# A change to a kernel

A Trainium2 kernel in raw Bass. Each change is traced through the code before it is run; then its result is given, and at the end why.

## The inputs

From the reference program:

~~~python
D_MODEL = 1024
BATCH = 1
SEQ = 256
DEPTH = 2
POOL_WINDOWS = (2, 4, 8, 16)
POOL_GROUP = 128
POOL_WIDTH = POOL_GROUP * len(POOL_WINDOWS)
ATTN_HEADS = 8
HEAD_DIM = 64
ATTN_WIDTH = ATTN_HEADS * HEAD_DIM
MOBA_BLOCK = 256
MOBA_TOPK = 3
Q_CHUNK = 64
RNN_BLOCKS = 10
RNN_BLOCK = 128
RNN_WIDTH = RNN_BLOCKS * RNN_BLOCK
RNN_CONV = 4
RG_C = 8.0
D_FF = 2816
FFN_CONV = 3
EPS = 1e-6
NEG_INF = -1e30
N_EVEN = (DEPTH + 1) // 2
N_ODD = DEPTH // 2
N_MIXERS = 2
N_SSD_LAYERS = (DEPTH + N_MIXERS - 1) // N_MIXERS
N_MLA_LAYERS = DEPTH // N_MIXERS
N_SUBLAYERS = 3
FFN_RES_WEIGHT = 0.5
NORM_EPS = 1e-6
SSD_EXPAND = 2
D_INNER = SSD_EXPAND * D_MODEL
SSD_HEAD_DIM = 64
SSD_HEADS = D_INNER // SSD_HEAD_DIM
SSD_GROUPS = 8
SSD_HEADS_PER_GROUP = SSD_HEADS // SSD_GROUPS
SSD_STATE = 128
SSD_CONV = 5
SSD_CHUNK = 128
SSD_CONV_CH = D_INNER + 2 * SSD_GROUPS * SSD_STATE
SSD_IN = D_INNER + SSD_CONV_CH + 2 * SSD_HEADS
SSD_NORM_GROUP = D_INNER // SSD_GROUPS
MLA_HEADS = 16
def setup_inputs(seed=0):
    out = dict(first_inputs(seed))
    for name, value in second_inputs(seed + 1).items():
        if name != "x":
            out[name + "_2"] = value
    return out
def setup_inputs(seed=0):
    import zlib
    import numpy as np
    out = dict(_drawn_inputs(seed))
    spreads = {}
    factors = {'pa_q_gain': 4.872,
     'pa_k_gain': 5.288,
     'rg_conv_b': 2.82,
     'rg_b_a': 8.0,
     'rg_b_x': 8.0,
     'ffn_conv_b': 4.939,
     'ssd_conv_b_2': 7.462,
     'ssd_d_2': 8.0,
     'ssd_norm_g_2': 3.054,
     'mla_q_norm_g_2': 8.0,
     'mla_kv_norm_g_2': 7.453,
     'mla_q_head_g_2': 8.0,
     'mla_k_head_g_2': 8.0}
    for name, (base, spread) in spreads.items():
        noise = np.random.default_rng([zlib.crc32(name.encode()), seed]).standard_normal(out[name].shape)
        drawn = base * np.exp(spread * noise) if base else spread * noise
        out[name] = jnp.asarray(drawn.astype(out[name].dtype))
    for name, factor in factors.items():
        out[name] = (out[name] * factor).astype(out[name].dtype)
    return out
~~~

## The kernel

This version passes the check below. Parts that the changes do not touch are left out, as marked.

~~~python
from contextlib import ExitStack
import numpy as np
import concourse.bass as bass
from concourse import mybir
F32 = mybir.dt.float32
F32R = mybir.dt.float32r
I32 = mybir.dt.int32
BF16 = mybir.dt.bfloat16
ALU = mybir.AluOpType
ACT = mybir.ActivationFunctionType
AX = mybir.AxisListType
P = 128
T = 256
D = 1024
KD = D // P
# ... lines 16 to 18 left out
RAW = 4
SPLIT = 2
HALF = SLAB // 2
RNN = 10
HEADS1, HD1 = 8, 64
SSD_H, SSD_G = 32, 8
MLA_H = 16
EPS = 1e-6
# ... lines 27 to 34 left out
N0, _n = {}, 0
for _name, _s in STAGES:
    N0[_name] = _n
# ... lines 38 to 59 left out
COL, _c = {}, 0
# ... lines 61 to 67 left out
    COL[_name] = _c
    _c += _s
NPAR = _c
CON, _c = {}, 0
# ... lines 72 to 74 left out
    CON[_name] = _c
    _c += _s
NCON = _c
# ... lines 78 to 93 left out
    def link(self, ins):
        self.wait(self.put(ins))
# ... lines 96 to 102 left out
def build(nc, x, slabs, par, con, tab, small, cvec, pos, wmod, out):
    with ExitStack() as ctx:
# ... lines 105 to 114 left out
        XH = sb("XH", [P, KD, T], F32R)
        XL = sb("XL", [P, KD, T], F32R)
        hh_at = (nc.sbuf_base + 31) // 32 * 32
        HH = sb("HH", [P, KF, T], F32R)
        hl_at = (nc.sbuf_base + 31) // 32 * 32
        HL = sb("HL", [P, KF, T], F32R)
        A1 = sb("A1", [P, 16, T])
        A2 = sb("A2", [P, 16, T])
        S = sb("S", [P, 4096])
        PAR = sb("PAR", [P, NPAR])
        CN = sb("CN", [P, NCON])
# ... lines 126 to 129 left out
        MOD = sb("MOD", [P, 2 * 72])
        MG = sb("MG", [P, 2 * 24])
        GT = sb("GT", [P, 2 * 24])
        R = sb("R", [P, 2 * T])
        c4 = sb("c4", [P, 4 * RNN])
        tiny = sb("tiny", [P, 256])
        zero = sb("zero", [1, P], BF16)
        CS = sb("CS", [P, T])
# ... lines 138 to 149 left out
        QH = over("QH", [P, MLA_H, T], F32, hh_at)
        KH = over("KH", [P, MLA_H, T], F32, hl_at)
        SW = A2[:, 0:12, :].rearrange("p a (b c) -> p (a b) c", c=P)
        INV = A2[:, 12:16, :]
        DIST = A1[:, 8:10, :].rearrange("p a t -> p (a t)")
        VT1 = A1[:, 10:14, :].rearrange("p (k a) t -> p k (a t)", k=2)
        VT2 = A2[:, 0:8, :].rearrange("p (k a) t -> p k (a t)", k=2)
        KPS, KR = A2[:, 8, :], A2[:, 9, :]
        PAD = 16
        UP = over("UP", [P, 3, 4, PAD + T], F32, hh_at)
        VRAW = over("VRAW", [P, 4, T], F32, hl_at)
        CAT1 = over("CAT1", [P, KD, T], F32, hl_at + 4 * T * 4)
        bank = [ctx.enter_context(nc.psum_tensor(f"bank{b}", [P, 512], F32)) for b in range(8)]
        names = """par_loaded late_loaded hi_ready lo_ready slab_used even_evacuated odd_evacuated
# ... lines 164 to 166 left out
            angle_ready table_ready decay_z decay_u decay_l c4_ready
            qk_squares qk_sum qk_var qk_norm v_kept v_turned vt_ready pooled pool_mixed pool_kept
            cat_hi scores_ready shift_ready exp_ready prob_ready turn_ready turned_ready
            head_ready head_kept
            ri_ready it_ready ix_ready rg_exp rg_arg rg_root
# ... lines 172 to 179 stand in the diff
        mod_loaded = [sem(f"mod_loaded{k}") for k in range(2)]
        evacuated = (q["even_evacuated"], q["odd_evacuated"])
        block = ctx.enter_context(nc.Block())
        def col(name, k=0, i=None, step=0):
            at = COL[name] + k
            return PAR[:, at:at + 1] if i is None else PAR[:, bass.ds(i * step + at, 1)]
        def col_span(name, w, k=0):
            return PAR[:, COL[name] + k:COL[name] + k + w]
        def con_mat(name, w=P):
            return CN[:, CON[name]:CON[name] + w]
        ident, ones = con_mat("ident"), con_mat("ones")
        def up_count(name, s):
            return evacuated[s % 2], (EV0, OD0)[s % 2][name] + s // 2 + 1
        @block.sync
        def _(sp):
            sp.dma_start(X[:], x).then_inc(q["par_loaded"], 16)
            sp.dma_start(CN[:], con).then_inc(q["par_loaded"], 16)
            sp.dma_start(PAR[:], par).then_inc(q["par_loaded"], 16)
            def load(k, n, i=None):
                sp.wait_ge(q["lo_ready"], plus(2 * (n - RAW + 1), i, 2 * RAW))
                src = slabs[n] if i is None else slabs[i * RAW + n]
                sp.dma_start(raw[:, k, :], src).then_inc(raw_loaded[k], 16)
# ... lines 202 to 214 left out
        def _(pe):
            mm = nc.tensor.matmul
# ... lines 217 to 269 left out
            def down_stage(stage, before=None):
                pe.wait_ge(q["h_ready"], HID[stage] + 1)
                for b in range(4, 8):
                    mm(bank[b][:, 0:2], zero[:, :], zero[:, 0:2], start=True, stop=False,
                       skip_group_check=True)
# ... lines 275 to 309 left out
            def attention(done, heads, query, key, value, pairs):
                def scores(h):
                    if h >= 2:
                        pe.wait_ge(q["exp_ready"], done + h - 1)
                    for j in range(2):
                        last = mm(bank[h % 2][:, j * T:(j + 1) * T], query(h, j), key(h),
                                  start=(j == 0), stop=(j == 1), skip_group_check=True)
                    last.then_inc(q["scores_ready"], 1)
                def turn(h):
                    pe.wait_ge(q["prob_ready"], done + h + 1)
                    if h >= 2:
                        pe.wait_ge(q["turned_ready"], done + h - 1)
                    for k in range(2):
                        for j in range(2):
                            at = (h % 2) * 512 + j * T + k * P
                            last = nc.tensor.transpose(bank[2 + h % 2][:, k * T + j * P:k * T + (j + 1) * P],
                                                       S[:, at:at + P], ident)
                    last.then_inc(q["turn_ready"], 1)
                def output(h):
                    pe.wait_ge(q["turned_ready"], done + h + 1)
                    pair, row = h // 2, h % 2 * 64
                    if row == 0 and pair >= 2:
                        pe.wait_ge(q["head_kept"], pairs + pair - 1)
                    for k in range(2):
                        at = 1024 + (h % 2) * 512 + k * T
                        last = mm(bank[4 + pair % 2][row:row + 64, 0:T], value(h, k),
                                  S[:, at:at + T], start=(k == 0), stop=(k == 1), skip_group_check=True)
                    last.then_inc(q["head_ready"], 1)
                scores(0)
                scores(1)
                for h in range(heads):
                    if h + 2 < heads:
                        scores(h + 2)
                    turn(h)
                    if h:
                        output(h - 1)
                output(heads - 1)
# ... lines 347 to 368 left out
            for g in range(4):
                last = mm(bank[6 + g // 2][:, g % 2 * T:(g % 2 + 1) * T], SW[:, g, :],
                          UP[:, 0, g, PAD:PAD + T], start=(g % 2 == 0), stop=(g % 2 == 1),
                          skip_group_check=True)
# ... lines 373 to 378 left out
            def gates(s):
# ... lines 380 to 383 left out
                mm(bank[4 + s % 2][:, 0:T], SW[:, 4 + s, :], S[:, at:at + T], start=True, stop=False,
                   skip_group_check=True)
# ... lines 386 to 404 left out
            def ssd_between(s):
# ... lines 406 to 410 left out
                if s == 22:
                    pe.wait_ge(q["exponents_ready"], 1)
                    pe.wait_ge(q["xs_turned"], 8)
                    for v in range(4):
                        src = S[0:64, 2048 + (v // 2) * T + v % 2 * P:2048 + (v // 2) * T + v % 2 * P + P]
# ... lines 416 to 453 left out
            for h in range(SSD_H):
# ... lines 455 to 464 left out
                for j in range(2):
                    last = mm(bank[6 + pair % 2][row:row + 64, 0:T], XST[:, j, pair, row:row + 64],
                              MT[:, h % 2, j, :], start=(j == 0), stop=(j == 1), skip_group_check=True)
                last.then_inc(q["y_ready"], 1)
            group_sums(SSD_G - 1, 6).then_inc(q["ysum_ready"], 1)
            def spread(g):
# ... lines 471 to 473 left out
                mm(bank[g % 4][:, 0:T], ones, A2[:, g, :], start=True, stop=True).then_inc(q["yspread_ready"], 1)
# ... lines 475 to 478 left out
            up_stage("g01_up", 8)
            down_stage("g01_down")
            norm()
            up_stage("g10_up", 9)
            down_stage("g10_down")
# ... lines 484 to 507 stand in the diff
                    if m % 2 == 0:
                        pe.wait_ge(q["lo_ready"], 2 * n + m // 2 + 1)
                        if s >= 2:
                            pe.wait_ge(q["mq_kept"], 2 * s + m // 2 - 3)
                    for kt in range(3):
                        last = three(bank[s % 2 * 2 + m // 2][:, m % 2 * T:(m % 2 + 1) * T], n, 4 * m + kt,
                                     XH[:, kt, :], XL[:, kt, :], start=(m % 2 == 0 and kt == 0))
                    if m == 1:
                        last.then_inc(q["first_queries"], 1)
                last.then_inc(q["slab_used"], 1)
                if s:
                    mq_sum(2 * s - 2)
                    mq_sum(2 * s - 1)
            mq_sum(6)
# ... lines 522 to 533 stand in the diff
                    if m % 4 == 0:
                        pe.wait_ge(q["lo_ready"], 2 * n + m // 4 + 1)
                    if m % 2 == 0:
# ... lines 537 to 559 stand in the diff
                      lambda h, j: QH[:, h, j * P:(j + 1) * P],
                      lambda h: KH[:, h, :],
                      lambda h, k: VT2[:, k, h * 64:(h + 1) * 64], HEADS1 // 2)
            up_stage("mla_out", 12)
            norm(6)
# ... lines 565 to 567 left out
        def _(act):
            f = nc.scalar.activation
            def split_hi(n, i=None):
# ... lines 571 to 575 left out
                for h in range(2):
                    at = slice(h * HALF, (h + 1) * HALF)
                    f(hi[:, n % SPLIT, at], raw[:, n % RAW, at], ACT.Copy).then_inc(q["hi_ready"], 1)
            def down_stage(stage, between={}):
                loops = SLABS[stage] // 4 if SLABS[stage] > 8 and not between else 0
                if loops:
                    with act.Fori(0, loops) as i:
                        for s in range(4):
                            split_hi(N0[stage] + s + 2, i)
# ... lines 585 to 589 left out
            def norm(stage, layer=0, shift=None, bank_of_sums=3, then=None):
# ... lines 591 to 593 left out
                for m, w in ((0, 2), (2, 2), (4, 2), (6, 1), (7, 1)):
                    if k:
                        act.wait_ge(q["resid_ready"], 8 * (k - 1) + m + w)
                    f(S[:, m * T:(m + w) * T], X[:, m:m + w, :].rearrange("p a t -> p (a t)"),
                      ACT.Square).then_inc(q["squares_ready"], w)
                act.wait_ge(q["sum_ready"], k + 1)
                f(tiny[:, 52:54], bank[bank_of_sums][:, 0:2], ACT.Sqrt, scale=1.0 / D,
                  bias=tiny[:, 59:60]).then_inc(q["norm_ready"], 1)
                split_hi(N0[stage] + 1)
                for kt in range(KD):
                    act.wait_ge(q["scaled_ready"], 8 * k + kt + 1)
                    if shift is None:
                        f(XH[:, kt, :], S[:, kt * T:(kt + 1) * T], ACT.Copy).then_inc(q["xh_ready"], 1)
                    else:
                        f(XH[:, kt, :], S[:, kt * T:(kt + 1) * T], ACT.Identity,
                          bias=MOD[:, 72 * layer + shift + kt:72 * layer + shift + kt + 1]).then_inc(q["xh_ready"], 1)
                if then is not None:
                    f(tiny[:, 61:62], tiny[:, 60:61], then)
            def conv_ffn(stage, layer):
                def pair(p, i=None):
                    b = p % 2
                    for side in range(2):
# ... lines 616 to 620 left out
                        for m in range(2):
                            k = 2 * p + m + 22 * side
                            last = f(S[:, b * 1024 + side * 512 + m * T:b * 1024 + side * 512 + (m + 1) * T],
                                     bank[n % 4][:, m * T:(m + 1) * T], ACT.Identity,
                                     scale=col(f"fconv{layer}", 88 + k, i, 4),
                                     bias=col(f"fconvb{layer}", k, i, 4))
# ... lines 627 to 637 left out
            def gated_ffn(stage):
                def pair(p, i=None):
                    b = p % 2
                    n = N0[stage] + 2 * p
# ... lines 642 to 645 left out
                    f(S[:, 2048 + b * 512:2560 + b * 512], bank[n % 4][:, :],
                      ACT.Silu).then_inc(evacuated[0], 1)
# ... lines 648 to 653 left out
                pair(10)
            def attention(done, heads, scale, scores, cat, pairs):
                def exps(h):
                    act.wait_ge(q["shift_ready"], done + h + 1)
                    if h >= 2:
# ... lines 659 to 665 stand in the diff
                def keep_pair(p):
                    act.wait_ge(q["head_ready"], done + 2 * p + 2)
                    f(cat(p), bank[4 + p % 2][:, 0:T], ACT.Copy).then_inc(q["head_kept"], 1)
                exps(0)
                for h in range(heads):
                    if h + 1 < heads:
                        exps(h + 1)
                    act.wait_ge(q["turn_ready"], done + h + 1)
                    if h >= 2:
                        act.wait_ge(q["head_ready"], done + h - 1)
                    at = 1024 + h % 2 * 512
                    f(S[:, at:at + 512], bank[2 + h % 2][:, :], ACT.Copy).then_inc(q["turned_ready"], 1)
                    if h % 2 and h >= 3:
                        keep_pair((h - 3) // 2)
                keep_pair(heads // 2 - 1)
            cats = [0]
            def cat_hi(cat):
                cats[0] += 1
                for k in range(4):
                    last = f(XH[:, 2 * k:2 * k + 2, :], cat[:, 2 * k:2 * k + 2, :], ACT.Copy)
# ... lines 686 to 692 left out
            for s in range(8):
                split_hi(s + 2)
                act.wait_ge(q["slab_used"], s + 1)
                if s < 2:
                    if s == 0:
                        act.wait_ge(q["pool_steps"], 1)
                    f(UP[:, 0, 2 * s:2 * s + 2, PAD:PAD + T],
                      bank[s % 4][:, :].rearrange("p (a t) -> p a t", a=2), ACT.Copy).then_inc(evacuated[s % 2], 1)
                elif s < 6:
                    f(S[:, (s - 2) * 512:(s - 1) * 512], bank[s % 4][:, :],
                      ACT.Square).then_inc(q["qk_squares"], 1)
                else:
                    f(VRAW[:, 2 * (s - 6):2 * (s - 5), :],
                      bank[s % 4][:, :].rearrange("p (a t) -> p a t", a=2), ACT.Copy).then_inc(evacuated[s % 2], 1)
                if 3 <= s <= 6:
                    at = 2048 + (s - 3) * 512
                    act.wait_ge(q["qk_var"], s - 2)
                    f(S[:, at:at + 512], S[:, at:at + 512], ACT.Sqrt).then_inc(q["qk_norm"], 1)
            act.wait_ge(q["v_turned"], 1)
# ... lines 712 to 718 stand in the diff
            for g in range(4):
                last = f(CAT1[:, g, :], bank[6 + g // 2][:, g % 2 * T:(g % 2 + 1) * T], ACT.Copy,
                         scale=col("pool_scale", g))
            last.then_inc(q["act_steps"], 1)
            act.wait_ge(q["act_steps"], 1)
            act.wait_ge(q["head_kept"], 4)
            cat_hi(CAT1)
            for s in range(3):
                split_hi(N0["pa_out"] + s + 2)
            norm("f0_up", bank_of_sums=6, then=ACT.Gelu_apprx_tanh)
            conv_ffn("f0_up", 0)
            def softplus_1():
                f(tiny[:, 20:30], col_span("lam", 10), ACT.Abs).then_inc(q["act_steps"], 1)
                act.wait_ge(q["act_steps"], 2)
                f(tiny[:, 20:30], tiny[:, 20:30], ACT.Exp, scale=-1.0).then_inc(q["decay_z"], 1)
                f(tiny[:, 50:51], col("a_log"), ACT.Exp).then_inc(q["decay_z"], 1)
            def softplus_2():
                act.wait_ge(q["decay_u"], 1)
                f(tiny[:, 40:50], tiny[:, 30:40], ACT.Ln).then_inc(q["decay_l"], 1)
            down_stage("f0_down", {3: softplus_1, 4: softplus_2})
            norm("rg_in", then=ACT.Gelu_apprx_tanh)
            def gate_tanhs(s):
                act.wait_ge(q["ri_ready"], s + 1)
                f(A1[:, s, :], bank[4 + s % 2][:, 0:T], ACT.Tanh, scale=0.5,
                  bias=c4[:, 2 * RNN + s:2 * RNN + s + 1])
                f(S[:, 512 + s % 2 * T:512 + (s % 2 + 1) * T], bank[4 + s % 2][:, T:2 * T], ACT.Tanh,
                  scale=0.5, bias=c4[:, 3 * RNN + s:3 * RNN + s + 1]).then_inc(q["it_ready"], 1)
            act.wait_ge(q["c4_ready"], 1)
            for s in range(RNN):
# ... lines 748 to 753 left out
                f(S[:, s % 2 * T:(s % 2 + 1) * T], bank[n % 4][:, T:2 * T], ACT.Identity,
                  scale=col("rconv", 30 + s), bias=col("rconvb", s)).then_inc(q["lin_ready"], 1)
# ... lines 756 to 759 left out
            for s in range(RNN):
                at = 1024 + s * T
                f(S[:, at:at + T], A1[:, s, :], ACT.Tanh, scale=c4[:, s:s + 1],
                  bias=c4[:, s:s + 1]).then_inc(q["act_steps"], 1)
                act.wait_ge(q["act_steps"], 2 + RNN + s + 1)
                f(A1[:, s, :], A1[:, s, :], ACT.Exp, scale=c4[:, RNN + s:RNN + s + 1],
                  bias=c4[:, RNN + s:RNN + s + 1]).then_inc(q["rg_exp"], 1)
            for s in range(RNN):
                at = 1024 + s * T
                act.wait_ge(q["rg_arg"], s + 1)
                f(S[:, at:at + T], S[:, at:at + T], ACT.Sqrt).then_inc(q["rg_root"], 1)
# ... lines 771 to 788 left out
            for s in range(25):
# ... lines 790 to 792 left out
                if s < 16:
                    if s >= 2:
                        act.wait_ge(q["silu_ready"], s - 1)
                    for m in range(2):
                        last = f(S[:, s % 2 * 512 + m * T:s % 2 * 512 + (m + 1) * T],
                                 bank[n % 4][:, m * T:(m + 1) * T], ACT.Identity,
                                 scale=col("sconv", 64 + 2 * s + m), bias=col("sconvb", 2 * s + m))
# ... lines 800 to 802 left out
                elif s == 16:
                    ssd_silu(15)
                    f(S[0:64, 2048:2304], bank[n % 4][0:64, 0:T], ACT.Identity,
                      bias=PAR[0:64, COL["dt_bias"]:COL["dt_bias"] + 1]).then_inc(evacuated[0], 1)
                else:
                    f(A1[:, 2 * (s - 17):2 * (s - 16), :],
                      bank[n % 4][:, :].rearrange("p (a t) -> p a t", a=2), ACT.Silu).then_inc(evacuated[s % 2], 1)
                if s == 17:
                    act.wait_ge(evacuated[0], EV0["ssd_in"] + 9)
                    f(S[0:64, 2304:2560], S[0:64, 2048:2304], ACT.Abs).then_inc(q["act_steps"], 1)
                    act.wait_ge(q["act_steps"], 2 + 2 * RNN + 1)
                    f(S[0:64, 2304:2560], S[0:64, 2304:2560], ACT.Exp, scale=-1.0).then_inc(q["dt_z"], 1)
# ... lines 815 to 818 left out
            def group_squares(g):
                act.wait_ge(q["yz_ready"], 2 * g + 2)
                f(S[:, g % 2 * 512:(g % 2 + 1) * 512].rearrange("p (a t) -> p a t", a=2),
                  A1[:, 2 * g:2 * g + 2, :], ACT.Square).then_inc(q["ysq_ready"], 1)
            for h in range(SSD_H):
# ... lines 824 to 830 left out
                f(E[:, 2:6:3, :], bank[b + 1][:, T:2 * T].rearrange("p (a t) -> p a t", a=2), ACT.Exp,
                  bias=cols[:, 3, 32 + h:33 + h]).then_inc(q["decay_made"], 1)
                act.wait_ge(q["decay_made"], h + 1)
                f(E[:, 1, :], E[:, 1, :], ACT.Copy, scale=cols[:, 0, h:h + 1])
                f(E[:, 2, :], E[:, 2, :], ACT.Copy, scale=cols[:, 1, 32 + h:33 + h]).then_inc(q["decay_ready"], 1)
# ... lines 836 to 838 left out
            f(tiny[:, 61:62], tiny[:, 60:61], ACT.Sqrt)
            act.wait_ge(q["ysum_kept"], 1)
            f(tiny[:, 80:96], tiny[:, 64:80], ACT.Sqrt, scale=1.0 / 256, bias=tiny[:, 59:60]).then_inc(q["yroot_ready"], 1)
            for g in range(SSD_G):
                act.wait_ge(q["yn_ready"], g + 1)
                f(HH[:, 2 * g:2 * g + 2, :], A1[:, 2 * g:2 * g + 2, :], ACT.Copy).then_inc(q["yh_ready"], 1)
# ... lines 845 to 850 left out
            gated_ffn("g10_up")
            down_stage("g10_down")
            norm("mla_in", 1, 24)
            for s in range(3):
                n = N0["mla_in"] + s
# ... lines 856 to 873 stand in the diff
                    split_hi(n + 2)
                    act.wait_ge(q["first_queries"], u // 2 + 1)
# ... lines 876 to 911 stand in the diff
            cat_hi(A1)
            for s in range(3):
                split_hi(N0["mla_out"] + s + 2)
            norm("g11_up", 1, 48, 6, ACT.Silu)
            gated_ffn("g11_up")
            down_stage("g11_down")
        @block.vector
        def _(dve):
            v = nc.vector
            step = Steps(dve, q["vec_steps"])
            stt = v.scalar_tensor_tensor
            def two(ap, a=2):
                return ap.rearrange("p (a t) -> p a t", a=a)
            def split_lo(n, i=None, halves=(0, 1)):
                if n >= NSLABS:
                    return
                for h in halves:
                    dve.wait_ge(q["hi_ready"], plus(2 * n + h + 1, i, 8))
                    at = slice(h * HALF, (h + 1) * HALF)
                    v.tensor_tensor(lo[:, n % SPLIT, at], raw[:, n % RAW, at],
                                    hi[:, n % SPLIT, at].bitcast(F32), ALU.subtract).then_inc(q["lo_ready"], 1)
# ... lines 933 to 950 left out
            def residual(stage, gate=None, more=True):
# ... lines 952 to 954 left out
                for k in range(4):
                    if k == 3 and more:
                        fold_squares(norms[0])
                    if stage in HID:
# ... lines 959 to 961 left out
                        else:
                            dve.wait_ge(q["slab_used"], N0[stage] + SLABS[stage])
# ... lines 964 to 1025 left out
            def hidden(buf, stage, p, i=None, made=None):
                at = 2 * p
                hh, hl = ((HH[:, at:at + 2, :], HL[:, at:at + 2, :]) if i is None else
# ... lines 1029 to 1032 left out
            def conv_ffn(stage, layer, gelus):
                def pair(p, i=None):
                    b = p % 2
                    for side in range(2):
# ... lines 1037 to 1052 left out
                        last.then_inc(evacuated[side], 1)
# ... lines 1054 to 1067 left out
            def gated_ffn(stage):
                def gated_pair(p, i=None):
                    b = p % 2
                    n = N0[stage] + 2 * p
                    split_lo(n + 2, i)
                    split_lo(n + 3, i)
# ... lines 1074 to 1081 left out
                    hh, hl = ((HH[:, at:at + 2, :], HL[:, at:at + 2, :]) if i is None else
                              (HH[:, bass.ds(i * 4 + at, 2), :], HL[:, bass.ds(i * 4 + at, 2), :]))
                    v.tensor_copy(hh, two(buf)).then_inc(evacuated[1], 1)
                    e, val = up_count(stage, 2 * p + 1)
                    dve.wait_ge(e, plus(val, i, 2))
                    v.tensor_tensor(hl, two(buf), hh.bitcast(F32), ALU.subtract).then_inc(q["h_ready"], 1)
                gated_pair(0)
                gated_pair(1)
                with dve.Fori(0, 4) as i:
                    step.enter(i, 2)
                    gated_pair(2, i)
# ... lines 1093 to 1099 stand in the diff
                        s = two(bank[h % 2][:, :])
                    else:
                        if h >= 2:
                            dve.wait_ge(q["turn_ready"], done + h - 1)
                        buf = S[:, h % 2 * 512:h % 2 * 512 + 512]
                        step.link(stt(out=buf, in0=DIST, scalar=slopes[h] / scale, in1=bank[h % 2][:, :],
                                      op0=ALU.mult, op1=ALU.add))
# ... lines 1107 to 1113 stand in the diff
                        maxima(h + 1)
                    t = tiny[:, h % 2 * 8:h % 2 * 8 + 8]
                    dve.wait_ge(q["exp_ready"], done + h + 1)
                    step.link(v.reciprocal(t[:, 6:8], t[:, 4:6]))
                    for j in range(2):
                        at = h % 2 * 512 + j * T
                        last = v.tensor_scalar(S[:, at:at + T], S[:, at:at + T], t[:, 6 + j:7 + j], None,
                                               ALU.mult)
                    last.then_inc(q["prob_ready"], 1)
            cats = [0]
            def cat_lo(cat):
                for k in range(4):
                    dve.wait_ge(q["cat_hi"], 4 * cats[0] + k + 1)
                    v.tensor_tensor(XL[:, 2 * k:2 * k + 2, :], cat[:, 2 * k:2 * k + 2, :],
                                    XH[:, 2 * k:2 * k + 2, :].bitcast(F32), ALU.subtract).then_inc(q["x_ready"], 2)
                cats[0] += 1
            def log1p_rest(z, u, lg, tmp, y, out_):
                step.link(v.tensor_scalar(tmp, u, 1.0, None, ALU.is_equal))
                step.link(stt(out=u, in0=u, scalar=-1.0, in1=tmp, op0=ALU.add, op1=ALU.add))
                step.link(v.reciprocal(u, u))
# ... lines 1134 to 1136 left out
                return stt(out=out_, in0=y, scalar=0.0, in1=lg, op0=ALU.max, op1=ALU.add)
# ... lines 1138 to 1143 left out
            v.tensor_copy(maskr[:, :], CN[:, CON["mask_f"]:CON["mask_f"] + 2 * P]).then_inc(q["identr_ready"], 1)
# ... lines 1145 to 1147 left out
            def head_norm(s):
                at = 2048 + (s - 2) * 512
                dve.wait_ge(q["qk_norm"], s - 1)
                stt(out=A1[:, 2 * (s - 2):2 * (s - 1), :], in0=two(bank[s][:, :] if s < 4 else bank[s - 4][:, :]),
                    scalar=col("q_gain" if s < 4 else "k_gain"), in1=two(S[:, at:at + 512]),
                    op0=ALU.mult, op1=ALU.mult).then_inc(evacuated[s % 2], 1)
            for s in range(8):
                split_lo(s + 2)
                if 3 <= s <= 6:
# ... lines 1157 to 1160 left out
                    v.reciprocal(S[:, at:at + 512], S[:, at:at + 512]).then_inc(q["qk_var"], 1)
# ... lines 1162 to 1245 left out
            for s in range(25):
                n = N0["ssd_in"] + s
                split_lo(n + 2)
                if s < 16:
                    dve.wait_ge(q["lin_ready"], LIN["ssd_in"] + s + 1)
                    marks = [0, 0]
                    for k, d in ((0, 2), (1, 1), (3, -1), (4, -2)):
                        for m in range(2):
                            base = s % 2 * 512 + m * T
                            src = bank[n % 4][:, m * T:(m + 1) * T]
                            if d > 0:
                                zt, src = S[:, base + d:base + T], src[:, 0:T - d]
                            else:
                                zt, src = S[:, base:base + T + d], src[:, -d:T]
# ... lines 1260 to 1293 left out
            def gate_y(pair):
# ... lines 1295 to 1300 left out
                v.tensor_tensor(A1[:, pair, :], A1[:, pair, :], t, ALU.mult).then_inc(q["yz_ready"], 1)
            for h in range(SSD_H):
# ... lines 1303 to 1317 left out
                v.tensor_tensor(MT[:, h % 2], E[:, 0:4, :].rearrange("p (j a) t -> p j (a t)", j=2),
                                two(bank[g % 2][:, :]), ALU.mult).then_inc(q["mt_ready"], 1)
# ... lines 1320 to 1323 left out
            v.tensor_copy(tiny[:, 78:80], bank[6][:, T:T + 2]).then_inc(q["ysum_kept"], 1)
# ... lines 1325 to 1337 left out
            for g in range(SSD_G):
# ... lines 1339 to 1341 left out
                for k in (2 * g, 2 * g + 1):
                    last = stt(out=A1[:, k, :], in0=A1[:, k, :], scalar=col("snorm", k), in1=bank[g % 4][:, 0:T],
# ... lines 1344 to 1354 left out
            residual("g01_down", 16)
            norm("g10_up", 24, 72)
            gated_ffn("g10_up")
            down_stage("g10_down")
            residual("g10_down", 24)
# ... lines 1360 to 1416 stand in the diff
            gated_ffn("g11_up")
            down_stage("g11_down")
            residual("g11_down", 40, more=False)
        @block.gpsimd
        def _(pool):
# ... lines 1422 to 1426 left out
            pool.dma_start(A2[:, 0:12, :].rearrange("p a t -> p (a t)"), small).then_inc(q["late_loaded"], 16)
            pool.dma_start(A2[:, 12:16, :].rearrange("p a t -> p (a t)"), tab[:, 0:4 * T]).then_inc(q["late_loaded"], 16)
# ... lines 1429 to 1431 left out
            for e in evacuated:
                pool.wait_ge(e, 1)
            src = UP[:, 0]
            for lvl in range(4):
                w = 1 << lvl
                dst = UP[:, 1 + lvl % 2]
                prev = src if lvl == 0 else UP[:, 1 + (lvl - 1) % 2]
# ... lines 1439 to 1450 left out
            def unit(k, n, i, layer, load):
# ... lines 1452 to 1454 left out
                half = D // 2
# ... lines 1456 to 1462 left out
                if load:
                    pool.wait_ge(q["mod_summed"], plus(n + 1, i, 2))
                    src = wmod[n + 2] if i is None else wmod[i * 2 + (n + 2)]
                    pool.dma_start(modw[:, k, :], src).then_inc(mod_loaded[k], 16)
# ... lines 1467 to 1490 left out
def _constants():
# ... lines 1492 to 1511 left out
    rows = np.arange(T).reshape(2, P).T
# ... lines 1513 to 1517 left out
def _layout(i):
# ... lines 1519 to 1550 left out
    def rows(a):
# ... lines 1552 to 1589 left out
~~~

## The check

Each version is built for the chip and then run in the instruction-level simulator with its race detector on. The run must end, and the outputs must be finite and agree with the reference within bounds. A version can fail by a data race, a semaphore race, a deadlock, NaN or inf, wrong values, a read of memory that it has not written, or a refusal by the build. The simulator fills memory that was never written with NaN and refuses most reads of bytes that still belong to an earlier tile.

## Change 1, to the kernel above

~~~diff
--- before.py
+++ after.py
@@ -172,8 +172,8 @@
             silu_ready dt_kept dt_z dt_u dt_log exponents_ready xs_turn xs_turned
             col_turn cols_ready cb_ready expo_ready decay_ready mt_ready y_ready yz_ready
             ysq_ready ysum_ready ysum_kept yroot_ready ydiag_ready yspread_ready yn_ready yh_ready decay_made
-            lat_kept lat_sum lat_var lat_root lat_scaled lat_hi pe_scaled rope_summed rope_kept
-            mq_kept mq_sum mq_var mq_root mq_ready mk_kept mk_sum mk_var mk_root mk_ready
+            lat_kept lat_sum lat_root lat_hi pe_scaled rope_summed
+            mq_kept mq_sum mq_var mq_root mq_ready mk_kept mk_sum mk_var mk_root mk_diag mk_spread mk_ready
             mv_turn mv_turned out_stored""".split()
         q = {name: sem(name) for name in names}
         raw_loaded = [sem(f"raw_loaded{k}") for k in range(RAW)]
@@ -484,24 +484,32 @@
             norm()
             up_stage("mla_in", 10)
             pe.wait_ge(q["lat_kept"], 3)
-            for k in range(3):
-                mm(bank[4][:, 0:T], ones, S[:, k * T:(k + 1) * T], start=(k == 0), stop=False,
-                   skip_group_check=True)
-            for k in range(3, 5):
-                mm(bank[4][:, T:2 * T], ones, S[:, k * T:(k + 1) * T], start=False, stop=False,
-                   skip_group_check=True)
-            mm(bank[5][:, 0:T], con_mat("rope_rows"), S[:, 5 * T:6 * T], start=True,
-               stop=True).then_inc(q["lat_sum"], 1)
+            for c, tiles in ((0, (0, 1, 2)), (2, (3, 4))):
+                for j in range(2):
+                    for k in tiles:
+                        mm(bank[4][:, c + j:c + j + 1], S[:, k * T + j * P:k * T + (j + 1) * P], ones[:, 0:1],
+                           start=(c == 0 and j == 0 and k == 0), stop=False, skip_group_check=True)
+            for j in range(2):
+                mm(bank[4][:, 4 + j:5 + j], A2[64:96, 8, j * P:(j + 1) * P],
+                   CN[64:96, CON["ones"]:CON["ones"] + 1], start=False, stop=False, skip_group_check=True)
+            for k in (3, 4):
+                last = mm(bank[5][:, 0:T], ones, S[:, k * T:(k + 1) * T], start=(k == 3), stop=(k == 4))
+            last.then_inc(q["lat_sum"], 1)
             pe.wait_ge(q["pe_scaled"], 1)
             mm(bank[6][:, 0:T], con_mat("rope_sum"), A1[:, 5, :], start=True,
                stop=True).then_inc(q["rope_summed"], 1)
             pe.wait_ge(q["x_ready"], 88)
+            def head_sums(b, at, u, rows, c):
+                for hh in range(2):
+                    for j in range(2):
+                        last = mm(bank[b][:, c + 2 * hh + j:c + 2 * hh + j + 1],
+                                  S[0:rows, at + hh * T + j * P:at + hh * T + (j + 1) * P],
+                                  CN[0:rows, CON["ones"]:CON["ones"] + 1],
+                                  start=(c == 0 and hh == 0 and j == 0), stop=False, skip_group_check=True)
+                return last
             def mq_sum(u):
                 pe.wait_ge(q["mq_kept"], u + 1)
-                if u >= 2:
-                    pe.wait_ge(q["mq_ready"], u - 1)
-                mm(bank[4 + u % 2][:, :], con_mat("rows96"), S[:, u % 2 * 512:u % 2 * 512 + 512],
-                   start=True, stop=True).then_inc(q["mq_sum"], 1)
+                head_sums(7, u % 2 * 512, u, 96, 4 * u).then_inc(q["mq_sum"], 1)
             for s in range(4):
                 n = N0["mla_uq"] + s
                 for m in range(4):
@@ -522,12 +530,15 @@
             mq_sum(7)
             def mk_sum(u):
                 pe.wait_ge(q["mk_kept"], u + 1)
+                last = head_sums(4 + u // 4, u % 4 * 512, u, 64, 4 * (u % 4))
+                if u % 4 == 3:
+                    last.then_inc(q["mk_sum"], 1)
+            def mk_spread(u):
+                pe.wait_ge(q["mk_diag"], u + 1)
                 if u >= 2:
-                    pe.wait_ge(q["mk_var"], u - 1)
-                else:
-                    pe.wait_ge(q["mq_ready"], 8)
-                mm(bank[4 + u % 2][:, :], CN[0:64, CON["ones"]:CON["ones"] + P],
-                   S[0:64, u % 2 * 512:u % 2 * 512 + 512], start=True, stop=True).then_inc(q["mk_sum"], 1)
+                    pe.wait_ge(q["mk_ready"], u - 1)
+                mm(bank[6 + u % 2][:, :], ones, S[:, 2048 + u % 2 * 512:2560 + u % 2 * 512], start=True,
+                   stop=True).then_inc(q["mk_spread"], 1)
             for s in range(2):
                 n = N0["mla_ukv"] + s
                 for m in range(8):
@@ -537,23 +548,26 @@
                         if s == 0:
                             pe.wait_ge(q["mq_kept"], 5 + m // 2)
                         else:
-                            pe.wait_ge(q["mk_ready"], m // 2 + 1)
+                            pe.wait_ge(q["mk_kept"], m // 2 + 1)
                     for kt in range(2):
                         last = three(bank[m // 2][:, m % 2 * T:(m % 2 + 1) * T], n, 2 * m + kt,
                                      XH[:, 3 + kt, :], XL[:, 3 + kt, :], start=(m % 2 == 0 and kt == 0))
+                    if m % 2 and s:
+                        mk_sum(m // 2)
                 last.then_inc(q["slab_used"], 1)
-                for u in range(4):
-                    mk_sum(4 * s + u)
+            for u in range(4):
+                mk_spread(u)
+            for u in range(4, 8):
+                mk_sum(u)
             for r in range(4):
                 j, half = r % 2, r // 2
-                if r >= 2:
-                    pe.wait_ge(q["mv_turned"], r - 1)
-                pe.wait_ge(q["mk_kept"], 4 * half + 4)
                 for v in range(8):
-                    last = nc.tensor.transpose(bank[6 + r % 2][:, v * 64:(v + 1) * 64],
+                    last = nc.tensor.transpose(bank[r][:, v * 64:(v + 1) * 64],
                                                A1[64:P, 8 * half + v, j * P:(j + 1) * P],
                                                CN[64:P, CON["ident"] + 64:CON["ident"] + P])
                 last.then_inc(q["mv_turn"], 1)
+            for u in range(4, 8):
+                mk_spread(u)
             pe.wait_ge(q["mv_turned"], 4)
             pe.wait_ge(q["mk_ready"], 8)
             attention(HEADS1, MLA_H,
@@ -659,7 +673,7 @@
                         act.wait_ge(q["turn_ready"], done + h - 1)
                     for j in range(2):
                         at = h % 2 * 512 + j * T
-                        last = f(S[:, at:at + T], scores(h, j), ACT.Exp, scale=scale,
+                        last = f(S[:, at:at + T], scores(h, j), ACT.Exp, scale=scale(h, j),
                                  bias=tiny[:, h % 2 * 8 + 2 + j:h % 2 * 8 + 3 + j],
                                  accum_out=tiny[:, h % 2 * 8 + 4 + j:h % 2 * 8 + 5 + j])
                     last.then_inc(q["exp_ready"], 1)
@@ -712,7 +726,7 @@
             for j in range(2):
                 last = f(VT1[:, j, :], bank[2 + j][:, :], ACT.Copy)
             last.then_inc(q["vt_ready"], 1)
-            attention(0, HEADS1, HD1 ** -0.5,
+            attention(0, HEADS1, lambda h, j: HD1 ** -0.5,
                       lambda h, j: S[:, h % 2 * 512 + j * T:h % 2 * 512 + (j + 1) * T],
                       lambda p: CAT1[:, 4 + p, :], 0)
             act.wait_ge(q["pool_mixed"], 1)
@@ -856,18 +870,23 @@
                 split_hi(n + 2)
                 act.wait_ge(q["slab_used"], n + 1)
                 two = bank[n % 4][:, :].rearrange("p (a t) -> p a t", a=2)
-                f(A1[:, 2 * s:2 * s + 2, :], two, ACT.Copy).then_inc(evacuated[s % 2], 1)
-                f(S[:, 2 * s * T:2 * (s + 1) * T].rearrange("p (a t) -> p a t", a=2), two,
-                  ACT.Square).then_inc(q["lat_kept"], 1)
-            act.wait_ge(q["lat_var"], 1)
-            f(R[:, :], R[:, :], ACT.Sqrt).then_inc(q["lat_root"], 1)
-            for k in range(5):
-                act.wait_ge(q["lat_scaled"], k + 1)
-                f(XH[:, k, :], A1[:, k, :], ACT.Copy).then_inc(q["lat_hi"], 1)
-            def mq_root(u):
-                act.wait_ge(q["mq_var"], u + 1)
-                at = 2048 + u % 2 * 512
-                f(S[:, at:at + 512], S[:, at:at + 512], ACT.Sqrt).then_inc(q["mq_root"], 1)
+                for t in (2 * s, 2 * s + 1):
+                    g = col("mqn", t) if t < 3 else col("mkn", t - 3) if t < 5 else col("mkh")
+                    last = f(A1[:, t, :], two[:, t % 2, :], ACT.Copy, scale=g)
+                if s < 2:
+                    last = f(S[:, 2 * s * T:2 * (s + 1) * T].rearrange("p (a t) -> p a t", a=2), two, ACT.Square)
+                else:
+                    f(S[:, 4 * T:5 * T], two[:, 0, :], ACT.Square)
+                    last = f(KPS, two[:, 1, :], ACT.Square)
+                last.then_inc(q["lat_kept"], 1)
+            act.wait_ge(q["lat_kept"], 3)
+            for t in range(5):
+                f(XH[:, t, :], A1[:, t, :], ACT.Copy).then_inc(q["lat_hi"], 1)
+            act.wait_ge(q["lat_sum"], 1)
+            f(tiny[:, 116:118], bank[4][:, 0:2], ACT.Sqrt, scale=1.0 / 384, bias=tiny[:, 59:60])
+            f(tiny[:, 118:120], bank[4][:, 2:4], ACT.Sqrt, scale=1.0 / 256, bias=tiny[:, 59:60])
+            f(R[64:P, 0:T], bank[5][64:P, 0:T], ACT.Sqrt, scale=1.0 / 256,
+              bias=tiny[64:P, 59:60]).then_inc(q["lat_root"], 1)
             for u in range(8):
                 n = N0["mla_uq"] + u // 2
                 if u % 2 == 0:
@@ -876,36 +895,35 @@
                 else:
                     act.wait_ge(q["slab_used"], n + 1)
                 if u >= 2:
-                    mq_root(u - 2)
+                    act.wait_ge(q["mq_sum"], u - 1)
                     act.wait_ge(q["mq_ready"], u - 1)
                 src = bank[u // 2 % 2 * 2 + u % 2]
                 f(S[:, u % 2 * 512:u % 2 * 512 + 512], src[:, :], ACT.Square)
                 f(S[:, 1024 + u % 2 * 512:1536 + u % 2 * 512], src[:, :], ACT.Copy,
                   scale=col("mqh")).then_inc(q["mq_kept"], 1)
-            mq_root(6)
-            mq_root(7)
-            def mk_root(u):
-                act.wait_ge(q["mk_var"], u + 1)
-                at = 2048 + u % 2 * 512
-                f(S[:, at:at + 512], S[:, at:at + 512], ACT.Sqrt).then_inc(q["mk_root"], 1)
+            act.wait_ge(q["mq_var"], 1)
+            f(tiny[:, 160:192], tiny[:, 128:160], ACT.Sqrt, bias=tiny[:, 59:60]).then_inc(q["mq_root"], 1)
+            act.wait_ge(q["mq_ready"], 8)
             for u in range(8):
                 n = N0["mla_ukv"] + u // 4
-                if u:
-                    mk_root(u - 1)
                 if u % 4 == 0:
                     split_hi(n + 2)
                     act.wait_ge(q["slab_used"], n + 1)
-                if u == 0:
-                    act.wait_ge(q["mq_sum"], 8)
-                if u >= 2:
-                    act.wait_ge(q["mk_sum"], u - 1)
+                if u == 4:
+                    act.wait_ge(q["mk_sum"], 1)
                 src = bank[u % 4]
-                f(S[0:64, u % 2 * 512:u % 2 * 512 + 512], src[0:64, :], ACT.Square)
+                f(S[0:64, u % 4 * 512:u % 4 * 512 + 512], src[0:64, :], ACT.Square)
+                f(KH[0:64, 2 * u:2 * u + 2, :], src[0:64, :].rearrange("p (a t) -> p a t", a=2), ACT.Copy,
+                  scale=PAR[0:64, COL["mkh"]:COL["mkh"] + 1])
                 f(A1[64:P, 2 * u:2 * u + 2, :], src[64:P, :].rearrange("p (a t) -> p a t", a=2),
                   ACT.Copy).then_inc(q["mk_kept"], 1)
-            mk_root(7)
+                if u % 4 == 3:
+                    s = u // 4
+                    act.wait_ge(q["mk_var"], s + 1)
+                    f(tiny[:, 224 + 16 * s:240 + 16 * s], tiny[:, 192 + 16 * s:208 + 16 * s], ACT.Sqrt,
+                      bias=tiny[:, 59:60]).then_inc(q["mk_root"], 1)
             act.wait_ge(q["mk_ready"], 8)
-            attention(HEADS1, MLA_H, 96 ** -0.5,
+            attention(HEADS1, MLA_H, lambda h, j: tiny[:, 160 + 2 * h + j:161 + 2 * h + j],
                       lambda h, j: bank[h % 2][:, j * T:(j + 1) * T],
                       lambda p: A1[:, p, :], HEADS1 // 2)
             act.wait_ge(q["head_kept"], 12)
@@ -1093,7 +1111,7 @@
                     gated_pair(3, i)
                     step.leave(4)
                 gated_pair(10)
-            def attention(done, heads, scale, slopes=None):
+            def attention(done, heads, scale=None, slopes=None):
                 def maxima(h):
                     dve.wait_ge(q["scores_ready"], done + h + 1)
                     if slopes is None:
@@ -1107,7 +1125,11 @@
                         s = two(buf)
                     t = tiny[:, h % 2 * 8:h % 2 * 8 + 8]
                     step.link(v.tensor_reduce(t[:, 0:2], s, AX.X, ALU.max))
-                    v.tensor_scalar(t[:, 2:4], t[:, 0:2], -scale, None, ALU.mult).then_inc(q["shift_ready"], 1)
+                    if scale is None:
+                        stt(out=t[:, 2:4], in0=t[:, 0:2], scalar=-1.0, in1=tiny[:, 160 + 2 * h:162 + 2 * h],
+                            op0=ALU.mult, op1=ALU.mult).then_inc(q["shift_ready"], 1)
+                    else:
+                        v.tensor_scalar(t[:, 2:4], t[:, 0:2], -scale, None, ALU.mult).then_inc(q["shift_ready"], 1)
                 maxima(0)
                 for h in range(heads):
                     if h + 1 < heads:
@@ -1360,57 +1382,75 @@
             norm("mla_in", 32, 96)
             for s in range(3):
                 split_lo(N0["mla_in"] + s + 2)
-            dve.wait_ge(q["lat_sum"], 1)
-            v.tensor_scalar(R[:, 0:T], bank[4][:, 0:T], 1.0 / 384, EPS, ALU.mult, ALU.add)
-            step.link(v.tensor_scalar(R[:, T:2 * T], bank[4][:, T:2 * T], 1.0 / 256, EPS, ALU.mult, ALU.add))
-            v.reciprocal(R[:, :], R[:, :]).then_inc(q["lat_var"], 1)
-            step.link(v.tensor_copy(KPS, bank[5][:, 0:T]))
-            v5 = A1[:, 5, :]
-            step.link(v.tensor_scalar(v5, v5, col("mkh"), None, ALU.mult))
-            v.tensor_tensor(v5, v5, CS[:, :], ALU.mult).then_inc(q["pe_scaled"], 1)
-            dve.wait_ge(q["lat_root"], 1)
-            for k in range(5):
-                g = col("mqn", k) if k < 3 else col("mkn", k - 3)
-                rr = R[:, 0:T] if k < 3 else R[:, T:2 * T]
-                stt(out=A1[:, k, :], in0=A1[:, k, :], scalar=g, in1=rr, op0=ALU.mult,
-                    op1=ALU.mult).then_inc(q["lat_scaled"], 1)
             for k in range(5):
                 dve.wait_ge(q["lat_hi"], k + 1)
                 v.tensor_tensor(XL[:, k, :], A1[:, k, :], XH[:, k, :].bitcast(F32),
                                 ALU.subtract).then_inc(q["x_ready"], 1 if k < 4 else 4)
+            v5 = A1[:, 5, :]
+            v.tensor_tensor(v5, v5, CS[:, :], ALU.mult).then_inc(q["pe_scaled"], 1)
+            dve.wait_ge(q["lat_sum"], 1)
+            v.tensor_scalar(tiny[:, 112:114], bank[4][:, 4:6], 1.0 / 96, None, ALU.mult)
+            dve.wait_ge(q["lat_root"], 1)
+            step.link(v.reciprocal(tiny[:, 120:124], tiny[:, 116:120]))
+            step.link(stt(out=tiny[:, 124:128], in0=tiny[:, 120:124], scalar=1.0 / 96, in1=tiny[:, 120:124],
+                          op0=ALU.mult, op1=ALU.mult))
             dve.wait_ge(q["rope_summed"], 1)
-            step.link(v.tensor_copy(KR[64:P, :], bank[6][64:P, 0:T]))
+            step.link(v.tensor_tensor(KR[64:P, :], bank[6][64:P, 0:T], R[64:P, 0:T], ALU.mult))
             def over_two(ap):
                 return ap.rearrange("p (a t) -> p a t", a=1).to_broadcast([ap.shape[0], 2, T])
             for u in range(8):
                 if u % 2 == 0:
                     split_lo(N0["mla_uq"] + u // 2 + 2)
-                r = S[:, 2048 + u % 2 * 512:2560 + u % 2 * 512]
                 t = S[:, 1024 + u % 2 * 512:1536 + u % 2 * 512]
-                dve.wait_ge(q["mq_sum"], u + 1)
-                step.link(v.tensor_scalar(r, bank[4 + u % 2][:, :], 1.0 / 96, EPS, ALU.mult, ALU.add))
-                v.reciprocal(r, r).then_inc(q["mq_var"], 1)
-                step.link(v.tensor_tensor(two(t), two(t), over_two(CS[:, :]), ALU.mult))
-                dve.wait_ge(q["mq_root"], u + 1)
-                v.tensor_tensor(QH[:, 2 * u:2 * u + 2, :], two(t), two(r), ALU.mult).then_inc(q["mq_ready"], 1)
-            for u in range(8):
-                if u % 4 == 0:
-                    split_lo(N0["mla_ukv"] + u // 4 + 2)
-                r = S[:, 2048 + u % 2 * 512:2560 + u % 2 * 512]
-                dve.wait_ge(q["mk_sum"], u + 1)
-                step.link(v.tensor_tensor(two(r), two(bank[4 + u % 2][:, :]), over_two(KPS), ALU.add))
-                step.link(v.tensor_scalar(r, r, 1.0 / 96, EPS, ALU.mult, ALU.add))
-                v.reciprocal(r, r).then_inc(q["mk_var"], 1)
-                dve.wait_ge(q["mk_root"], u + 1)
-                stt(out=KH[0:64, 2 * u:2 * u + 2, :], in0=two(bank[u % 4][0:64, :]),
-                    scalar=PAR[0:64, COL["mkh"]:COL["mkh"] + 1], in1=two(r[0:64, :]), op0=ALU.mult, op1=ALU.mult)
-                v.tensor_tensor(KH[64:P, 2 * u:2 * u + 2, :], over_two(KR[64:P, :]), two(r[64:P, :]),
-                                ALU.mult).then_inc(q["mk_ready"], 1)
+                dve.wait_ge(q["mq_kept"], u + 1)
+                v.tensor_tensor(QH[:, 2 * u:2 * u + 2, :], two(t), over_two(CS[:, :]), ALU.mult).then_inc(q["mq_ready"], 1)
+            def per_head(at, n):
+                return tiny[:, at:at + 2].rearrange("p (a t) -> p a t", a=1).to_broadcast([P, n, 2])
+            def heads_of(ap, n):
+                return ap.rearrange("p (a t) -> p a t", a=n)
+            raw_q, fac_q = tiny[:, 128:160], tiny[:, 160:192]
+            dve.wait_ge(q["mq_sum"], 8)
+            v.tensor_tensor(heads_of(raw_q, 16), heads_of(bank[7][:, 0:32], 16), per_head(124, 16),
+                            ALU.mult).then_inc(q["mq_var"], 1)
+            dve.wait_ge(q["mq_root"], 1)
+            step.link(v.reciprocal(raw_q, fac_q))
+            step.link(stt(out=heads_of(fac_q, 16), in0=heads_of(raw_q, 16), scalar=96 ** -0.5,
+                          in1=per_head(120, 16), op0=ALU.mult, op1=ALU.mult))
+            def key_diagonal(u):
+                if u >= 2:
+                    dve.wait_ge(q["mk_spread"], u - 1)
+                for k in range(4):
+                    at = 224 + 4 * u + k
+                    last = v.tensor_scalar(S[:, 2048 + u % 2 * 512 + k * P:2048 + u % 2 * 512 + (k + 1) * P],
+                                           ident, tiny[:, at:at + 1], None, ALU.mult)
+                last.then_inc(q["mk_diag"], 1)
+            for s in range(2):
+                split_lo(N0["mla_ukv"] + s + 2)
+            for s in range(2):
+                raw_k, fac_k = tiny[:, 192 + 16 * s:208 + 16 * s], tiny[:, 224 + 16 * s:240 + 16 * s]
+                dve.wait_ge(q["mk_sum"], s + 1)
+                step.link(v.tensor_tensor(heads_of(raw_k, 8), heads_of(bank[4 + s][:, 0:16], 8), per_head(126, 8),
+                                          ALU.mult))
+                v.tensor_tensor(heads_of(raw_k, 8), heads_of(raw_k, 8), per_head(112, 8),
+                                ALU.add).then_inc(q["mk_var"], 1)
+                dve.wait_ge(q["mk_root"], s + 1)
+                step.link(v.reciprocal(raw_k, fac_k))
+                step.link(v.tensor_tensor(heads_of(fac_k, 8), heads_of(raw_k, 8), per_head(122, 8), ALU.mult))
+                key_diagonal(4 * s)
+                for u in range(4 * s, 4 * s + 4):
+                    if u % 4 < 3:
+                        key_diagonal(u + 1)
+                    dve.wait_ge(q["mk_spread"], u + 1)
+                    low = KH[0:64, 2 * u:2 * u + 2, :]
+                    v.tensor_tensor(low, low, two(bank[6 + u % 2][0:64, :]), ALU.mult)
+                    v.tensor_tensor(KH[64:P, 2 * u:2 * u + 2, :], over_two(KR[64:P, :]),
+                                    two(bank[6 + u % 2][64:P, :]), ALU.mult).then_inc(q["mk_ready"], 1)
             for r in range(4):
                 j, half = r % 2, r // 2
                 dve.wait_ge(q["mv_turn"], r + 1)
-                v.tensor_copy(VT2[:, j, half * 512:(half + 1) * 512], bank[6 + r % 2][:, :]).then_inc(q["mv_turned"], 1)
-            attention(HEADS1, MLA_H, 96 ** -0.5)
+                v.tensor_scalar(VT2[:, j, half * 512:(half + 1) * 512], bank[r][:, :], tiny[:, 122 + j:123 + j],
+                                None, ALU.mult).then_inc(q["mv_turned"], 1)
+            attention(HEADS1, MLA_H)
             cat_lo(A1)
             residual("mla_out", 32)
             norm("g11_up", 40, 120)
~~~

### Trace

1. Hunks in order.
- Names: drops `lat_var lat_scaled rope_kept`; adds `mk_diag mk_spread`.
- PE: latent sums become columns 0..5 of bank 4, with a 128-row sum in bank 5. Query sums go to bank 7 columns 4u. Key sums go to banks 4 and 5. `mk_spread` uses banks 6/7. Value transposes use banks 0..3.
- ACT attention: `scale` becomes a function of (h, j), for MLA a `tiny` column.
- ACT `mla_in`: gains move into the copies, and the `evacuated` increment disappears. One root per query set and one per key half follow.
- DVE attention: the shift is multiplied by `tiny[:, 160+2h]`.
- DVE MLA: factors in `tiny` 112..255, key diagonals in S[2048:3072], and both `mla_ukv` `split_lo` calls placed before the key loop.

2. Latent sums, PE. `lat_kept` 3 covers S tiles 0..4 and KPS on all partitions. In bank 4 only c=0, j=0, k=0 has `start=True`. Later columns find their bits clear, because `first_mm` clears a whole bank over the written quadrants (the Trainium skill, PSUM page), so they overwrite and then accumulate. The operands A2[64:96] and CN[64:96] share a start partition. The arithmetic is sound.

3. Bank 4 readers. After `lat_sum` 1, ACT reads bank[4][:, 0:2] and 2:4, while DVE reads bank[4][:, 4:6]. Is the pair ordered? DVE waits only on `lat_hi` 5 and `lat_sum` 1; ACT's reads follow its `lat_hi` copies and the same `lat_sum`. Neither waits for the other. The PSUM page counts read against read on one bank and quadrant as a collision. An overlap is possible, though DVE first has its last XL subtract and the `v5` product to do. It remains a possible fault that depends on timing.

4. Query trips. u=0: ACT writes S[0:512] and S[1024:1536], `mq_kept` 1. u=2 waits `mq_sum` 1 and `mq_ready` 1 before overwriting the same halves; u=7 waits 6 and 6. PE puts u in bank 7 columns 4u..4u+3, up to column 31, with `start` only at u=0. DVE raises `mq_ready` from `mq_kept` alone, so it needs no root. It then waits `mq_sum` 8 and sets `mq_var` 1; ACT takes the root and sets `mq_root` 1. ACT then waits `mq_ready` 8, already met. Does ACT's wait on `mq_var` block PE? `mq_sum(6)` and `mq_sum(7)` need only `mq_kept` 7 and 8, already issued by ACT. This phase closes.

5. `tiny` bounds. For s=1, `fac_k` is 240:256 and the width is 256. For u=7, k=3, `224 + 4*u + k` is 255. In range.

6. Key trips on ACT, with N standing for N0["mla_ukv"].
- u=0: `split_hi(n + 2)` makes slab N+2; waits `slab_used` N+1; squares; `mk_kept` 1.
- u=1, 2: S[512..1535], `mk_kept` 3.
- u=3: `mk_kept` 4, then in the same trip `act.wait_ge(q["mk_var"], s + 1)` with s=0, value 1.
- u=4: only here does `split_hi(n + 2)` with n=N+1 produce slab N+3.

7. Can PE supply `mk_sum` 1 by then? In its s=1 trip, m=0 waits `mk_kept` 1 and m=1 calls `mk_sum(0)`. At m=7 `mk_sum(3)` waits `mk_kept` 4, which ACT has issued, and increments `mk_sum` to 1. Slab N+1 has its halves already: ACT's `split_hi` and DVE's `split_lo` for it came in the last query trips. PE itself is not the obstacle.

8. The same moment on DVE. Before any key work it runs `for s in range(2): split_lo(N0["mla_ukv"] + s + 2)`. s=0 waits `hi_ready` 2(N+2)+1 and +2, met by ACT's u=0. s=1 handles slab N+3 and waits `hi_ready` 2(N+3)+1. Does the guard `if n >= NSLABS: return` skip it? `mla_ukv` has two slabs, so N+3 is the second slab after it; `mla_out` and `g11_up` still follow, whose ACT code calls `split_hi(N0["mla_out"] + s + 2)`. The slab exists and the wait is real.

9. Who raises `hi_ready` for N+3? Only ACT's `split_hi`, at u=4, after the `mk_var` 1 wait of u=3. Who raises `mk_var`? Only the DVE line in the key loop, `v.tensor_tensor(heads_of(raw_k, 8), ..., ALU.add).then_inc(q["mk_var"], 1)`, which follows both `split_lo` calls. ACT waits for DVE, and DVE waits for ACT. The removed code had `split_lo` inside its u loop at `u % 4 == 0`, after the `mk_var` increments of u=0..3, so it had no such cycle. PE stops next in `mk_spread(0)`, waiting `mk_diag` 1.

10. A second count. The removed `.then_inc(evacuated[s % 2], 1)` in `mla_in` gave two even and one odd increment; no added line replaces it. The tables `EV0`/`OD0` stand in unseen lines that the diff leaves alone. In `g11_up`, DVE waits `up_count(stage, 2 * p + 1)`, which is OD0 + p + 1, for its own copy. That wait orders the copy only if OD0 includes the old odd increment. By inference the count is now one short and would stall later too, were step 9 absent.

11. Remaining places. The `key_diagonal` reuse of S[2048:] waits `mk_spread` u-1. Bank 6/7 reuse in `mk_spread` waits `mk_ready` u-1. Transposes into banks 0..3 come after `mk_sum(7)`, which waits `mk_kept` 8, so ACT's reads are done. VT2 and KPS share A2[:, 0:9] space only in slots 0..7 against 8. No certain fault appears here.

12. Weighing. The bank 4 reader pair in step 3 comes earlier but depends on timing. The cycle in steps 6 to 9 holds on every schedule, and step 10 points to another stall behind it. The forecast is that ACT, DVE and PE stop in the key phase and the run does not end.

Verdict before the run: it deadlocks (chance of passing: 2 in 100).

### Result

The version failed with a data race.

~~~text
PsumBankConflict: PSUM bank conflict (core 0): Activation READ(bank4) and the earlier DVE READ(bank4) both use PSUM bank 4, partitions 0-31, and nothing orders them: the earlier instruction is DVE instruction #1673 and engine Activation is only synchronized with DVE instructions through #1662.
Prior Instruction I-16766 : DVE TensorScalarPtr wait:S[lat_sum]>=1 out=[dt.float32@tiny_set+112:[[256, 128], [1, 2]]] in=[dt.float32@bank4_set+4:[[512, 128], [1, 2]], 0.010416666666666666] op0=AluOpType.mult reverse0=False op1=AluOpType.bypass reverse1=False apply_transpose=False is_tensor_scalar_addr=False is_scalar_tensor_tensor=False is_tensor_tensor_scan=False negate_second_output=False 
Current Instruction I-13184 : ACT Activation wait:S[lat_sum]>=1 out=[dt.float32@tiny_set+116:[[256, 128], [1, 2]]] in=[dt.float32@bank4_set:[[512, 128], [1, 2]], dt.float32@tiny_set+59:[[256, 128], [1, 1]], 0.0026041666666666665, 0] func=ActivationFunctionType.Sqrt 
~~~

## Trying a fix

Step 3 found it: the Activation square root into `tiny` 116 and DVE #1673 into `tiny` 112 both read bank 4 after `lat_sum`. Waiting for `lat_root` first orders them. The patch also mends the cycle of step 9 and the increments of step 10.

~~~diff
--- before.py
+++ after.py
@@ -874,4 +874,5 @@
                     g = col("mqn", t) if t < 3 else col("mkn", t - 3) if t < 5 else col("mkh")
                     last = f(A1[:, t, :], two[:, t % 2, :], ACT.Copy, scale=g)
+                last.then_inc(evacuated[s % 2], 1)
                 if s < 2:
                     last = f(S[:, 2 * s * T:2 * (s + 1) * T].rearrange("p (a t) -> p a t", a=2), two, ACT.Square)
@@ -1389,7 +1390,6 @@
             v5 = A1[:, 5, :]
             v.tensor_tensor(v5, v5, CS[:, :], ALU.mult).then_inc(q["pe_scaled"], 1)
-            dve.wait_ge(q["lat_sum"], 1)
+            dve.wait_ge(q["lat_root"], 1)
             v.tensor_scalar(tiny[:, 112:114], bank[4][:, 4:6], 1.0 / 96, None, ALU.mult)
-            dve.wait_ge(q["lat_root"], 1)
             step.link(v.reciprocal(tiny[:, 120:124], tiny[:, 116:120]))
             step.link(stt(out=tiny[:, 124:128], in0=tiny[:, 120:124], scalar=1.0 / 96, in1=tiny[:, 120:124],
@@ -1427,5 +1427,4 @@
             for s in range(2):
                 split_lo(N0["mla_ukv"] + s + 2)
-            for s in range(2):
                 raw_k, fac_k = tiny[:, 192 + 16 * s:208 + 16 * s], tiny[:, 224 + 16 * s:240 + 16 * s]
                 dve.wait_ge(q["mk_sum"], s + 1)
~~~

`lat_root` follows both Activation reads of bank 4, and Activation waits for nothing from the moved DVE line. With `split_lo` inside the key loop, `mk_var` 1 precedes the wait for slab N+3. The copies again give two even and one odd `evacuated` increments, which the unseen tables likely count. The risk is a further race or numerical fault in the rewritten attention; a pass is more likely than not. Chance of passing: 77 in 100.

The patched version passed the check.

The pass confirms the order on bank 4; nothing was run on a chip. It cures the fault and keeps the change, giving up the overlap of DVE's read with Activation's roots. "Activation waits for nothing from the moved DVE line" holds only until `lat_root`: later `mq_ready` waits stand behind it. The `evacuated` hunk rests on a guess at unseen tables; neither it nor the `split_lo` hunk was tested alone.

## Why change 1 failed

The deciding rule is on the Trainium skill's PSUM page: two engines on one bank and quadrant need an order, reads against reads and disjoint columns included. Before the change DVE alone read the latent sums in bank 4, and ACT took its roots from `R` in SBUF. A run on a chip could go wrong: the page reports `PSUM_COLLISION` and mostly wrong data for colliding readers. That needs the accesses to overlap in time; whether these short ones would was not run.

The trace in hindsight. Step 3 wrote "Neither waits for the other", then called the pair "a possible fault that depends on timing"; step 12 ranked it below the deadlock, so its forecast and the verdict named the wrong failure. The unchecked assumption was that the accesses must coincide. The check looks for order, and the missing order is the same on every schedule. The remark about DVE's earlier work proved no protection: the message has DVE's read first.

The cycle of steps 6 to 9 recounts correctly from the print, but no run reached it. In the patched version `split_lo` for s=1 follows the `mk_var` increment of s=0, so the cycle is absent. The missing `evacuated` increments of step 10 are restored as well; that stall remains an inference, not run.

To carry over. When two engines access one PSUM bank in the same quadrant, check that their accesses, reads included, are ordered against each other, not only after the TensorE write; treat a missing order as a certain failure of the race check, even for reads of disjoint columns.
